# A change to a kernel

A Trainium2 kernel in raw Bass for eight cores. Each change is traced through the code before it is run; then its result is given, and at the end why.

## The inputs

From the reference program:

~~~python
D_MODEL = 1024
BATCH = 8
SEQ = 8192
DEPTH = 1
DEC_BATCH = 32
DEC_SEQ = 2048
PAST_LEN = 128
MIX_WIDTH = D_MODEL
W_A = MIX_WIDTH // 2
W_B = MIX_WIDTH - W_A
HEAD_DIM = 64
N_HEADS_A = W_A // HEAD_DIM
N_HEADS_B = W_B // HEAD_DIM
CONV_A = 3
CONV_B = 31
RMS_EPS = 1e-6
LN_EPS = 1e-5
IN_COLS = 4 * W_A + 3 * W_B
SPLITS = (W_A, 2 * W_A, 3 * W_A, 4 * W_A, 4 * W_A + W_B, 4 * W_A + 2 * W_B)
kernel_name = "hybrid_gated_conv_conformer_encoder"
def setup_inputs(seed: int = 0) -> dict:
    key = jax.random.key(seed)
    ks = jax.random.split(key, 16)
    f32 = jnp.float32
    D = D_MODEL
    x_prompt = jax.random.normal(ks[0], (BATCH, SEQ, D), f32)
    x_sample = jax.random.normal(ks[1], (DEC_BATCH, DEC_SEQ, D), f32)
    c_prompt = jax.random.normal(ks[2], (BATCH, D), f32)
    c_sample = jax.random.normal(ks[3], (DEC_BATCH, D), f32)
    norm_g = 1.0 + 0.02 * jax.random.normal(ks[4], (DEPTH, D), f32)
    w_ada = jax.random.normal(ks[5], (DEPTH, D, 3 * D), f32) * (D ** -0.5)
    b_ada = 0.02 * jax.random.normal(ks[6], (DEPTH, 3 * D), f32)
    w_in = jax.random.normal(ks[7], (DEPTH, D, IN_COLS), f32) * (D ** -0.5)
    conv_a_w = jax.random.normal(ks[8], (DEPTH, CONV_A, W_A), f32) * (CONV_A ** -0.5)
    conv_b_w = jax.random.normal(ks[9], (DEPTH, CONV_B, W_B), f32) * (CONV_B ** -0.5)
    conv_b_b = 0.02 * jax.random.normal(ks[10], (DEPTH, W_B), f32)
    ln_g = 1.0 + 0.02 * jax.random.normal(ks[11], (DEPTH, W_B), f32)
    ln_b = 0.02 * jax.random.normal(ks[12], (DEPTH, W_B), f32)
    w_out = jax.random.normal(ks[13], (DEPTH, MIX_WIDTH, D), f32) * (MIX_WIDTH ** -0.5)
    final_g = 1.0 + 0.02 * jax.random.normal(ks[14], (D,), f32)
    return {"x_prompt": x_prompt, "x_sample": x_sample, "c_prompt": c_prompt, "c_sample": c_sample,
            "norm_g": norm_g, "w_ada": w_ada, "b_ada": b_ada, "w_in": w_in,
            "conv_a_w": conv_a_w, "conv_b_w": conv_b_w, "conv_b_b": conv_b_b,
            "ln_g": ln_g, "ln_b": ln_b, "w_out": w_out, "final_g": final_g}
~~~

## The kernel

This version passes the check below. Parts that the changes do not touch are left out, as marked.

~~~python
import contextlib
import numpy as np
import concourse.bass as bass
import concourse.mybir as mybir
from concourse.bass_utils import run_bass_kernel_spmd
F32 = mybir.dt.float32
BF16 = mybir.dt.bfloat16
AF = mybir.ActivationFunctionType
ALU = mybir.AluOpType
D = 1024
NT = 512
WA_ = 512
# ... lines 13 to 15 left out
NQ = 8
UW = NT + 32
XW = NT + 4 * (NQ - 1)
RMS_EPS = 1e-6
LN_EPS = 1e-5
N_CORES = 8
SEQ_TILES = (16, 4, 4, 4, 4)
class Tracker:
    ENGINES = ("tensor", "vector", "scalar", "gpsimd", "sync")
    def __init__(self, nc, stack):
        self.nc = nc
        self.stack = stack
        self.sems = {}
        self.count = {}
        self.streams = {e: [] for e in self.ENGINES}
        self.waited = {e: {} for e in self.ENGINES}
        self.lastw = {}
        self.readers = {}
# ... lines 34 to 37 left out
        for e in ("tensor", "vector", "scalar", "gpsimd"):
            self._sem(e)
    def _sem(self, key):
        if key not in self.sems:
            self.nsem += 1
            self.sems[key] = self.stack.enter_context(self.nc.semaphore("sm%d" % self.nsem))
            self.count[key] = 0
        return self.sems[key]
    def _need(self, eng, evs):
        need = {}
        for ev in evs:
            if ev is None:
                continue
            k, v = ev
            if v > need.get(k, 0):
                need[k] = v
        for k, v in need.items():
            if self.waited[eng].get(k, 0) >= v:
                continue
            self.waited[eng][k] = v
            sem = self.sems[k]
            self.streams[eng].append(lambda e, sem=sem, v=v: e.wait_ge(sem, v))
    def _deps(self, eng, reads, writes):
        evs = []
        for b in reads:
            evs.append(self.lastw.get(b))
        for b in writes:
            evs.append(self.lastw.get(b))
            evs.extend(self.readers.get(b, ()))
        return evs
    def _touch(self, reads, writes):
        self.clock += 1
        for b in reads:
            self.touch[b] = self.clock
        for b in writes:
            self.touch[b] = self.clock
    def op(self, eng, fn, reads=(), writes=(), signal=True):
        self._touch(reads, writes)
        self._need(eng, self._deps(eng, reads, writes))
        self.pending[eng].append((tuple(reads), tuple(writes)))
        if signal:
            self.count[eng] += 1
            v = self.count[eng]
            sem = self.sems[eng]
            self.streams[eng].append(lambda e, fn=fn, sem=sem: fn(e).then_inc(sem, 1))
            ev = (eng, v)
            for rs, ws in self.pending[eng]:
                for b in rs:
                    self.readers.setdefault(b, []).append(ev)
                for b in ws:
                    self.lastw[b] = ev
                    self.readers[b] = []
            self.pending[eng] = []
        else:
            self.streams[eng].append(lambda e, fn=fn: fn(e))
    def dma(self, eng, fn, reads=(), writes=(), semkey=None):
        self._touch(reads, writes)
        self._sem(semkey)
        self._need(eng, self._deps(eng, reads, writes))
        self.count[semkey] += 16
        v = self.count[semkey]
        sem = self.sems[semkey]
        self.streams[eng].append(lambda e, fn=fn, sem=sem: fn(e).then_inc(sem, 16))
        ev = (semkey, v)
        for b in reads:
            self.readers.setdefault(b, []).append(ev)
        for b in writes:
            self.lastw[b] = ev
            self.readers[b] = []
        return ev
    def emit(self):
        with self.nc.Block() as block:
            for name in self.ENGINES:
                stream = self.streams[name]
                if not stream:
                    continue
                def body(e, stream=stream):
                    for f in stream:
                        f(e)
                getattr(block, name)(body)
class Ring:
    def __init__(self, name, bufs, tracker):
        self.name, self.bufs, self.t = name, bufs, tracker
        self.pinned = set()
    def next(self, pin=False):
        cands = [j for j in range(len(self.bufs)) if j not in self.pinned]
        j = min(cands, key=lambda j: self.t.touch.get((self.name, j), -1 + 0.001 * j))
        self.t.clock += 1
        self.t.touch[(self.name, j)] = self.t.clock
        if pin:
            self.pinned.add(j)
        return self.bufs[j], (self.name, j)
    def unpin(self, key):
        self.pinned.discard(key[1])
def build_nc(seq_tiles=SEQ_TILES):
    nseq = len(seq_tiles)
    ntiles = sum(seq_tiles)
    tile_seq, tile_first, tile_last = [], [], []
# ... lines 136 to 145 left out
    bada_d = nc.dram_tensor("b_ada", [1, 3 * D], F32, kind="ExternalInput").ap()
# ... lines 147 to 152 left out
    wout_d = nc.dram_tensor("w_out", [D, D], F32, kind="ExternalInput").ap()
    fg_d = nc.dram_tensor("fg", [1, D], F32, kind="ExternalInput").ap()
    y_d = nc.dram_tensor("y", [ntiles * NT, D], F32, kind="ExternalOutput").ap()
    gate_d = nc.dram_tensor("gate_scratch", [nseq, D], F32).ap()
    with contextlib.ExitStack() as st:
        def sb(name, shape, dt):
            return st.enter_context(nc.sbuf_tensor(name, shape, dt))
        def ps(name, shape, dt):
            return st.enter_context(nc.psum_tensor(name, shape, dt))
        T = Tracker(nc, st)
        w_in_sb = sb("w_in_sb", [128, 8, INC], BF16)
        w_out_sb = sb("w_out_sb", [128, 8, D], BF16)
        WC = sb("WC", [128, 4, 4, NQ, 32], BF16)
# ... lines 166 to 169 left out
        ident = sb("ident", [128, 128], BF16)
        identf = sb("identf", [128, 128], F32)
        Cm = sb("Cm", [128, 128], F32)
        ones = sb("ones", [128, 8], F32)
# ... lines 174 to 176 left out
        scT = sb("scT", [128, 8, nseq], F32)
        ngT = sb("ngT_sb", [128, 8], F32)
        caT = sb("caT_sb", [128, 4 * KA], F32)
        cbb = sb("cbb_sb", [128, 4], F32)
        lng = sb("lng_sb", [128, 4], F32)
        lnb = sb("lnb_sb", [128, 4], F32)
        cbs = sb("cbs", [128, 4], F32)
# ... lines 184 to 199 stand in the diff
        rsA = sb("rsA", [128, 4], F32)
# ... lines 201 to 207 stand in the diff
        def mk_ident(t, key):
            T.op("gpsimd", lambda e: e.memset(t[:], 0.0), writes=[key])
            T.op("gpsimd", lambda e: e.affine_select(out=t[:], in_=t[:], compare_op=ALU.not_equal, fill=1.0,
                                                     base=0, pattern=[[-1, 128]], channel_multiplier=1),
                 reads=[key], writes=[key])
        wcnt = {"n": 0}
        def load_w_block(kind, blk):
            for kc in range(8):
                load_w_piece(kind, blk, kc)
        def load_w_piece(kind, blk, kc):
            if True:
                stg, skey = TP.next()
                if kind == "in":
                    src = win_d[kc * 128:(kc + 1) * 128, blk * NT:(blk + 1) * NT]
# ... lines 222 to 227 left out
                T.dma("sync", lambda e, stg=stg, src=src: e.dma_start(out=stg[:], in_=src), writes=[skey], semkey=("tpl", skey[1]))
# ... lines 229 to 235 left out
        def mk_block(t, key, val, diag=None):
# ... lines 237 to 243 left out
            if diag is not None:
                T.op("gpsimd", lambda e: e.affine_select(out=t[:], in_=t[:], compare_op=ALU.not_equal, fill=diag,
                                                         base=0, pattern=[[-1, 128]], channel_multiplier=1),
                     reads=[key], writes=[key])
# ... lines 248 to 251 left out
        for k4 in range(4):
            T.op("gpsimd", lambda e, k4=k4: e.affine_select(out=dg[:], in_=dg[:], compare_op=ALU.not_equal, fill=0.5,
                                                            base=-32 * k4, pattern=[[-1, 32]], channel_multiplier=1),
                 reads=["dg"], writes=["dg"])
        for i_ in range(2):
            T.op("gpsimd", lambda e, i_=i_: e.memset(u_sb[i_][:], 0.0), writes=[("u", i_)])
        T.op("gpsimd", lambda e: e.memset(ones[:], 1.0), writes=["ones"])
        T.op("gpsimd", lambda e: e.memset(mhalf[:], -0.5), writes=["mhalf"])
        small = [(cT_sb, cT_d.rearrange("(k p) s -> p k s", p=128), "cT"), (ngT, ng_d, "ngT"), (caT, ca_d, "caT"),
# ... lines 261 to 270 stand in the diff
        T.op("vector", lambda e: e.tensor_scalar(out=scT[:], in0=scT[:], scalar1=0.5, scalar2=None, op0=ALU.mult),
             reads=["scT"], writes=["scT"])
        def a_load(i):
            row0 = i * NT
            for sub in range(4):
                xbuf, xkey = XB.next(pin=True)
# ... lines 277 to 288 stand in the diff
            for sub in range(4):
                xbuf, xkey = a_prep.bufs[sub]
                T.op("gpsimd", lambda e, xbuf=xbuf, sub=sub: e.tensor_scalar(out=xs[:, sub, :], in0=xbuf[:], scalar1=rsA[:, sub:sub + 1],
                                                                             scalar2=1.0, op0=ALU.mult, op1=ALU.mult),
                     reads=[xkey, "rsA"], writes=[("xs", sub)])
# ... lines 294 to 300 stand in the diff
            for third in thirds:
                banks[third] = [PB.next(pin=True), PB.next(pin=True)]
            for kc in range(8):
                for third in thirds:
                    xbuf, xkey = XB.next()
                    T.dma("sync", lambda e, xbuf=xbuf, kc=kc, third=third: e.dma_start(
                        out=xbuf[:], in_=wada_d[kc * 128:(kc + 1) * 128, third * D:(third + 1) * D]),
                        writes=[xkey], semkey=("xl", xkey[1]))
                    for h in range(2):
                        bank, bkey = banks[third][h]
                        T.op("tensor", lambda e, bank=bank, xbuf=xbuf, kc=kc, h=h: e.matmul(
                            bank[0:nseq, :], lhsT=scT[:, kc, :], rhs=xbuf[:, h * NT:(h + 1) * NT], start=(kc == 0), stop=False),
                            reads=["scT", xkey], writes=[bkey], signal=(h == 1))
                    between()
            out = {}
            for third in thirds:
                t, key = bstage[third]
                for h in range(2):
                    bank, bkey = banks[third][h]
# ... lines 320 to 322 left out
            for third in thirds:
                mbuf, mkey = XB.next()
                for h in range(2):
                    bank, bkey = banks[third][h]
                    T.op("vector", lambda e, mbuf=mbuf, bank=bank, h=h: e.tensor_copy(
                        out=mbuf[0:nseq, h * NT:(h + 1) * NT], in_=bank[0:nseq, :]), reads=[bkey], writes=[mkey])
                    PB.unpin(bkey)
                out[third] = (mbuf, mkey)
            return out
        first_pieces = [("in", blk, kc) for blk in (5, 4, 0, 2) for kc in range(8)]
        def between():
            for _ in range(2):
                if first_pieces:
                    load_w_piece(*first_pieces.pop(0))
        a_prep(0)
        mb = mod_thirds([0, 1], between)
        while first_pieces:
            load_w_piece(*first_pieces.pop(0))
# ... lines 341 to 346 stand in the diff
        bank_sh, bkey_sh = PB.next()
        bank_sc, bkey_sc = PB.next()
        for kc in range(8):
            T.op("tensor", lambda e, kc=kc: e.transpose(out=bank_sh[:, kc * nseq:(kc + 1) * nseq],
                                                        in_=modbuf[0][0][0:nseq, kc * 128:(kc + 1) * 128],
                                                        identity=identf[0:nseq, 0:nseq]),
                 reads=[modbuf[0][1], "identf"], writes=[bkey_sh], signal=(kc == 7))
        for kc in range(8):
            T.op("tensor", lambda e, kc=kc: e.transpose(out=bank_sc[:, kc * nseq:(kc + 1) * nseq],
                                                        in_=modbuf[1][0][0:nseq, kc * 128:(kc + 1) * 128],
                                                        identity=identf[0:nseq, 0:nseq]),
                 reads=[modbuf[1][1], "identf"], writes=[bkey_sc], signal=(kc == 7))
        T.op("vector", lambda e: e.tensor_copy(out=shT[:].rearrange("p k s -> p (k s)"), in_=bank_sh[:, 0:8 * nseq]),
             reads=[bkey_sh], writes=["shT"])
        for kc in range(8):
            T.op("vector", lambda e, kc=kc: e.tensor_scalar(out=gsT[:, kc, :], in0=bank_sc[:, kc * nseq:(kc + 1) * nseq],
                                                            scalar1=1.0, scalar2=ngT[:, kc:kc + 1], op0=ALU.add, op1=ALU.mult),
                 reads=[bkey_sc, "ngT"], writes=["gsT"])
        bank_cb, bkey_cb = PB.next()
        T.op("tensor", lambda e: e.matmul(bank_cb[:, 0:4], lhsT=Cm[:], rhs=cbb[:], start=True, stop=True),
             reads=["Cm", "cbb"], writes=[bkey_cb])
        T.op("vector", lambda e: e.tensor_copy(out=cbs[:], in_=bank_cb[:, 0:4]), reads=[bkey_cb], writes=["cbs"])
        def build_conv_w():
            for j in range(4):
                T.op("vector" if j % 2 == 0 else "gpsimd", lambda e, j=j: e.tensor_tensor(
                    out=WC[:, j].rearrange("p g q c -> p (g q) c"),
                    in0=wsel[:, j].rearrange("p g q -> p (g q)").unsqueeze(2).to_broadcast([128, 4 * NQ, 32]),
# ... lines 374 to 403 stand in the diff
            for kc in range(8):
                T.op("tensor", lambda e, bank=bank, kc=kc: e.matmul(bank[:], lhsT=w_in_sb[:, kc, col0:col0 + 128], rhs=hT[:, kc, :],
# ... lines 406 to 442 stand in the diff
            T.op("scalar", lambda e, th=th, bank=bank: e.activation(out=th[:], in_=bank[:], func=AF.Silu), reads=[bkey], writes=[tkey])
# ... lines 444 to 455 stand in the diff
            acc, akey = TP.next()
            T.op("vector", lambda e: e.tensor_scalar(out=acc[:], in0=t1[:, j, 0:NT], scalar1=caT[:, j * KA:j * KA + 1], scalar2=None, op0=ALU.mult),
                 reads=[("t1", slot), "caT"], writes=[akey])
            for k in (1, 2):
# ... lines 460 to 467 stand in the diff
            for g in range(4):
                for k4 in range(4):
                    T.dma("sync", lambda e, g=g, k4=k4: e.dma_start(out=X[32 * k4:32 * k4 + 32, :, g, :],
                                                                    in_=u[32 * g:32 * g + 32, :, k4:k4 + XW]),
                          reads=[("u", slot)], writes=[("X", g, k4)], semkey="xfill")
        xkeys = [("X", g, k4) for g in range(4) for k4 in range(4)]
        def conv_b(j):
            bank, bkey = PB.next(pin=True)
            for q in range(NQ):
                for g in range(4):
                    T.op("tensor", lambda e, q=q, g=g: e.matmul(
                        bank[32 * g:32 * g + 32, :], lhsT=WC[:, j, g, q, :], rhs=X[:, j, g, 4 * q:4 * q + NT],
                        start=(q == 0), stop=(q == NQ - 1), tile_position=(0, 32 * g)),
                        reads=[("WC", j)] + xkeys, writes=[bkey], signal=(q == NQ - 1 and g == 3))
            zb, zkey = sqr.next(pin=True)
            T.op("scalar", lambda e: e.activation(out=zb[:], in_=bank[:], func=AF.Copy), reads=[bkey], writes=[zkey])
            return {"j": j, "bank": bank, "bkey": bkey, "zb": zb, "zkey": zkey}
        def ln_center(c):
            bank, zb = c["bank"], c["zb"]
            T.op("tensor", lambda e: e.matmul(bank[:], lhsT=Bn[:], rhs=zb[:], start=False, stop=True, skip_group_check=True),
                 reads=["Bn", c["zkey"]], writes=[c["bkey"]])
            T.op("scalar", lambda e: e.activation(out=zb[:], in_=bank[:], func=AF.Square, bias=cbs[:, c["j"]:c["j"] + 1], scale=1.0),
                 reads=[c["bkey"], "cbs"], writes=[c["zkey"]])
        def ln_var(c):
            zb = c["zb"]
            vb, vkey = PB.next(pin=True)
# ... lines 494 to 521 stand in the diff
                xbuf, xkey = XB.next(pin=True)
                T.dma("sync", lambda e, xbuf=xbuf, r=row0 + sub * 128: e.dma_start(out=xbuf[:], in_=x_d[r:r + 128, :]),
# ... lines 524 to 553 stand in the diff
            while fin:
                d_finish(*fin.pop(0))
        def d_finish(xbuf, xkey, r):
            c = cur["eidx"] % 8
            cur["eidx"] += 1
            jb, jkey = TP.next()
            T.op("scalar", lambda e: e.activation(out=jb[:].bitcast(BF16), in_=xbuf[:], func=AF.Square, accum_out=ssE[:, c:c + 1]),
                 reads=[xkey], writes=[jkey, ("ssE", c)])
            T.op("vector", lambda e: e.tensor_scalar(out=msE[:, c:c + 1], in0=ssE[:, c:c + 1], scalar1=1.0 / D, scalar2=RMS_EPS,
                                                     op0=ALU.mult, op1=ALU.add), reads=[("ssE", c)], writes=[("msE", c)])
            T.op("gpsimd", lambda e: e.tensor_tensor(out=rsE[:, c:c + 1], in0=msE[:, c:c + 1], in1=mhalf[:, 0:1], op=ALU.pow),
                 reads=[("msE", c), "mhalf"], writes=[("rsE", c)])
            T.op("vector", lambda e: e.scalar_tensor_tensor(out=xbuf[:], in0=xbuf[:], scalar=rsE[:, c:c + 1], in1=fg_bc[:],
                                                            op0=ALU.mult, op1=ALU.mult),
                 reads=[xkey, ("rsE", c), "fg_bc"], writes=[xkey])
# ... lines 569 to 633 stand in the diff
def _core_inputs(k, x_prompt, x_sample, c_prompt, c_sample, shared):
    xs4 = x_sample[4 * k:4 * k + 4].reshape(-1, D)
    x = np.concatenate([x_prompt[k], xs4], axis=0)
    cT = np.ascontiguousarray(np.concatenate([c_prompt[k][None], c_sample[4 * k:4 * k + 4]], axis=0).T)
    m = {"x": np.ascontiguousarray(x, dtype=np.float32), "cT": cT.astype(np.float32)}
    m.update(shared)
    return m
def _wsel(w):
    out = np.zeros((4, 32, 4, 4, NQ), np.float32)
    wk = w.reshape(KB, 4, 4, 32)
    for q in range(NQ):
        for k4 in range(4):
            if 4 * q + k4 < KB:
# ... lines 647 to 680 left out
~~~

## The check

Each version is built for the chip and then run in the instruction-level simulator with its race detector on. The run must end, and the outputs must be finite and agree with the reference within bounds. A version can fail by a data race, a semaphore race, a deadlock, NaN or inf, wrong values, a read of memory that it has not written, or a refusal by the build. The simulator fills memory that was never written with NaN and refuses most reads of bytes that still belong to an earlier tile.

## Change 1, to the kernel above

~~~diff
--- before.py
+++ after.py
@@ -184,16 +184,16 @@
         gsT = sb("gsT", [128, 8, nseq], F32)
         shT = sb("shT", [128, 8, nseq], F32)
         fg_bc = sb("fg_bc", [128, D], F32)
-        gate_bc = [sb("gate_bc%d" % i, [128, D], F32) for i in range(2)]
+        gate_bc = sb("gate_bc", [128, D], F32)
         xs = sb("xs", [128, 4, D], BF16)
         dmy = sb("dmy", [128, 2], F32)
         hT = sb("hT", [128, 8, NT], BF16)
-        yT = sb("yT", [128, 8, NT], BF16)
+        yT2 = [sb("yT%d" % i, [128, 8, NT], BF16) for i in range(2)]
         u_sb = [sb("u%d" % i, [128, 4, UW], BF16) for i in range(2)]
         X = sb("X", [128, 4, 4, XW], BF16)
         t1_sb = [sb("t1%d" % i, [128, 4, NT + 2], BF16) for i in range(2)]
         ga = sb("ga", [128, 4, NT], BF16)
-        gb = sb("gb", [128, 4, NT], BF16)
+        gb2 = [sb("gb%d" % i, [128, 4, NT], BF16) for i in range(2)]
         sqr = Ring("sq", [sb("sq%d" % i, [128, NT], BF16) for i in range(4)], T)
         ssA = sb("ssA", [128, 4], F32)
         msA = sb("msA", [128, 4], F32)
@@ -201,7 +201,7 @@
         ssE = sb("ssE", [128, 8], F32)
         msE = sb("msE", [128, 8], F32)
         rsE = sb("rsE", [128, 8], F32)
-        XB = Ring("xb", [sb("xb%d" % i, [128, D], F32) for i in range(8)], T)
+        XB = Ring("xb", [sb("xb%d" % i, [128, D], F32) for i in range(6)], T)
         TP = Ring("tp", [sb("tp%d" % i, [128, NT], F32) for i in range(5)], T)
         PB = Ring("pb", [ps("pb%d" % i, [128, NT], F32) for i in range(8)], T)
         cur = {"eidx": 0}
@@ -261,10 +261,13 @@
                  (wsel, wsel_d.rearrange("p (j g q) -> p j g q", j=4, g=4), "wsel"), (cbb, cbb_d, "cbb"), (lng, lng_d, "lng"), (lnb, lnb_d, "lnb")]
         for t, d, key in small:
             T.dma("sync", lambda e, t=t, d=d: e.dma_start(out=t[:], in_=d), writes=[key], semkey=("ld", key))
-        bstage = [(fg_bc, "fg_bc"), (gate_bc[0], ("gate_bc", 0)), (gate_bc[1], ("gate_bc", 1))]
-        for q, (t, key) in enumerate(bstage):
-            T.dma("sync", lambda e, t=t, q=q: e.dma_start(out=t[0:1, :], in_=bada_d[0:1, q * D:(q + 1) * D]),
-                  writes=[key], semkey=("ldb", q))
+        bstage = [(fg_bc, "fg_bc"), (gate_bc, "gate_bc"), (gate_bc, "gate_bc")]
+        def load_bias(third):
+            t, key = bstage[third]
+            T.dma("sync", lambda e: e.dma_start(out=t[0:1, :], in_=bada_d[0:1, third * D:(third + 1) * D]),
+                  writes=[key], semkey=("ldb", third))
+        load_bias(0)
+        load_bias(1)
         T.op("scalar", lambda e: e.activation(out=thc[:], in_=cT_sb[:], func=AF.Tanh, scale=0.5), reads=["cT"], writes=["thc"])
         T.op("vector", lambda e: e.scalar_tensor_tensor(out=scT[:], in0=thc[:], scalar=1.0, in1=cT_sb[:], op0=ALU.add, op1=ALU.mult),
              reads=["thc", "cT"], writes=["scT"])
@@ -277,12 +280,11 @@
                 T.dma("sync", lambda e, xbuf=xbuf, r=row0 + sub * 128: e.dma_start(out=xbuf[:], in_=x_d[r:r + 128, :]),
                       writes=[xkey], semkey=("xl", xkey[1]))
                 a_prep.bufs[sub] = (xbuf, xkey)
-        def a_compute(i):
-            for sub in range(4):
-                xbuf, xkey = a_prep.bufs[sub]
-                T.op("scalar", lambda e, xbuf=xbuf, sub=sub: e.activation(out=xs[:, sub, :], in_=xbuf[:], func=AF.Square,
-                                                                          accum_out=ssA[:, sub:sub + 1]),
-                     reads=[xkey], writes=[("xs", sub), "ssA"])
+        def a_square(i, sub):
+            xbuf, xkey = a_prep.bufs[sub]
+            T.op("scalar", lambda e: e.activation(out=xs[:, sub, :], in_=xbuf[:], func=AF.Square, accum_out=ssA[:, sub:sub + 1]),
+                 reads=[xkey], writes=[("xs", sub), "ssA"])
+        def a_scale(i):
             T.op("vector", lambda e: e.tensor_scalar(out=msA[:], in0=ssA[:], scalar1=1.0 / D, scalar2=RMS_EPS, op0=ALU.mult, op1=ALU.add),
                  reads=["ssA"], writes=["msA"])
             T.op("gpsimd", lambda e: e.tensor_tensor(out=rsA[:], in0=msA[:], in1=mhalf[:], op=ALU.pow), reads=["msA", "mhalf"], writes=["rsA"])
@@ -294,7 +296,9 @@
                 XB.unpin(xkey)
         def a_prep(i):
             a_load(i)
-            a_compute(i)
+            for sub in range(4):
+                a_square(i, sub)
+            a_scale(i)
         a_prep.bufs = [None] * 4
         def mod_thirds(thirds, between):
             banks = {}
@@ -341,6 +345,7 @@
         modbuf = [mb[0], mb[1], None]
         T.dma("sync", lambda e: e.dma_start(out=fg_bc[:], in_=fg_d.partition_broadcast(128)), writes=["fg_bc"], semkey="ld_fg")
         def gate_part():
+            load_bias(2)
             g = mod_thirds([2], lambda: None)[2]
             T.dma("sync", lambda e: e.dma_start(out=gate_d, in_=g[0][0:nseq, :]), reads=[g[1]], writes=["gate_d"], semkey="st_gate")
             load_gate(0)
@@ -374,30 +379,22 @@
                     in1=dg[:].unsqueeze(1).to_broadcast([128, 4 * NQ, 32]), op=ALU.mult),
                      reads=["dg", "wsel"], writes=[("WC", j)])
         def load_gate(s):
-            g = gate_bc[s % 2]
-            T.dma("sync", lambda e, g=g, s=s: e.dma_start(out=g[:], in_=gate_d[s:s + 1, :].partition_broadcast(128)),
-                  reads=["gate_d"], writes=[("gate_bc", s % 2)], semkey=("ld_gate", s % 2))
+            T.dma("sync", lambda e: e.dma_start(out=gate_bc[:], in_=gate_d[s:s + 1, :].partition_broadcast(128)),
+                  reads=["gate_d"], writes=["gate_bc"], semkey="ld_gate")
         def a_T(i):
             for kc in range(8):
                 a_T_group(i, kc)
         def a_T_group(i, kc):
             s = tile_seq[i]
-            if True:
-                bk, pkey = PB.next()
-                pt = bk[:].bitcast(BF16)[:, 0:NT]
-                for sub in range(4):
-                    T.op("tensor", lambda e, pt=pt, sub=sub, kc=kc: e.transpose(out=pt[:, sub * 128:(sub + 1) * 128],
-                                                                                in_=xs[:, sub, kc * 128:(kc + 1) * 128],
-                                                                                identity=ident[:]),
-                         reads=[("xs", sub), "ident"], writes=[pkey], signal=(sub == 3))
-                if kc % 2 == 0:
-                    T.op("scalar", lambda e, pt=pt, kc=kc, s=s: e.activation(out=hT[:, kc, :], in_=pt, func=AF.Identity,
-                                                                            scale=gsT[:, kc, s:s + 1], bias=shT[:, kc, s:s + 1]),
-                         reads=[pkey, "gsT", "shT"], writes=[("hT", kc)])
-                else:
-                    T.op("vector", lambda e, pt=pt, kc=kc, s=s: e.tensor_scalar(out=hT[:, kc, :], in0=pt, scalar1=gsT[:, kc, s:s + 1],
-                                                                               scalar2=shT[:, kc, s:s + 1], op0=ALU.mult, op1=ALU.add),
-                         reads=[pkey, "gsT", "shT"], writes=[("hT", kc)])
+            bk, pkey = PB.next()
+            pt = bk[:].bitcast(BF16)[:, 0:NT]
+            for sub in range(4):
+                T.op("tensor", lambda e, sub=sub: e.transpose(out=pt[:, sub * 128:(sub + 1) * 128],
+                                                              in_=xs[:, sub, kc * 128:(kc + 1) * 128], identity=ident[:]),
+                     reads=[("xs", sub), "ident"], writes=[pkey], signal=(sub == 3))
+                T.op("vector", lambda e: e.tensor_scalar(out=hT[:, kc, :], in0=pt, scalar1=gsT[:, kc, s:s + 1],
+                                                     scalar2=shT[:, kc, s:s + 1], op0=ALU.mult, op1=ALU.add),
+                 reads=[pkey, "gsT", "shT"], writes=[("hT", kc)])
         hT_keys = [("hT", kc) for kc in range(8)]
         def mm1(col0):
             bank, bkey = PB.next()
@@ -406,37 +403,33 @@
                                                                     start=(kc == 0), stop=(kc == 7)),
                      reads=[("w_in", col0 // NT), ("hT", kc)], writes=[bkey], signal=(kc == 7))
             return bank, bkey
-        def b1(i):
-            slot = i % 2
-            u, t1 = u_sb[slot], t1_sb[slot]
-            for j in range(4):
-                bank, bkey = mm1(2560 + j * 128)
-                th, tkey = TP.next()
-                T.op("scalar", lambda e, th=th, bank=bank: e.activation(out=th[:], in_=bank[:], func=AF.Tanh, scale=0.5),
-                     reads=[bkey], writes=[tkey])
-                bank2, bkey2 = mm1(2048 + j * 128)
-                T.op("vector", lambda e, th=th, bank2=bank2, j=j: e.scalar_tensor_tensor(
-                    out=u[:, j, 15:15 + NT], in0=th[:], scalar=1.0, in1=bank2[:], op0=ALU.add, op1=ALU.mult),
-                    reads=[tkey, bkey2], writes=[("u", slot)])
-            for j in range(4):
-                bank, bkey = mm1(0 + j * 128)
-                ain, akey = TP.next()
-                T.op("scalar", lambda e, ain=ain, bank=bank: e.activation(out=ain[:], in_=bank[:], func=AF.Copy), reads=[bkey], writes=[akey])
-                bank2, bkey2 = mm1(1024 + j * 128)
-                T.op("vector", lambda e, ain=ain, bank2=bank2, j=j: e.tensor_tensor(out=t1[:, j, 1:1 + NT], in0=bank2[:], in1=ain[:], op=ALU.mult),
-                     reads=[akey, bkey2], writes=[("t1", slot)])
-            up, t1p = u_sb[1 - slot], t1_sb[1 - slot]
+        def glu(i, j):
+            u = u_sb[i % 2]
+            bank, bkey = mm1(2560 + j * 128)
+            th, tkey = TP.next()
+            T.op("scalar", lambda e: e.activation(out=th[:], in_=bank[:], func=AF.Tanh, scale=0.5), reads=[bkey], writes=[tkey])
+            bank2, bkey2 = mm1(2048 + j * 128)
+            T.op("vector", lambda e: e.scalar_tensor_tensor(out=u[:, j, 15:15 + NT], in0=th[:], scalar=1.0, in1=bank2[:],
+                                                            op0=ALU.add, op1=ALU.mult),
+                 reads=[tkey, bkey2], writes=[("u", i % 2)])
+        def halo(i, bufs, name, n):
+            cur_, prv = bufs[i % 2], bufs[1 - i % 2]
+            ck, pk = (name, i % 2), (name, 1 - i % 2)
             if tile_first[i]:
-                T.op("gpsimd", lambda e: e.memset(u[:, :, 0:15], 0.0), writes=[("u", slot)])
-                T.op("gpsimd", lambda e: e.memset(t1[:, :, 0:1], 0.0), writes=[("t1", slot)])
+                T.op("gpsimd", lambda e: e.memset(cur_[:, :, 0:n], 0.0), writes=[ck])
             else:
-                T.op("gpsimd", lambda e: e.tensor_copy(out=u[:, :, 0:15], in_=up[:, :, NT:NT + 15]), reads=[("u", 1 - slot)], writes=[("u", slot)])
-                T.op("gpsimd", lambda e: e.tensor_copy(out=up[:, :, NT + 15:NT + 30], in_=u[:, :, 15:30]), reads=[("u", slot)], writes=[("u", 1 - slot)])
-                T.op("gpsimd", lambda e: e.tensor_copy(out=t1[:, :, 0:1], in_=t1p[:, :, NT:NT + 1]), reads=[("t1", 1 - slot)], writes=[("t1", slot)])
-                T.op("gpsimd", lambda e: e.tensor_copy(out=t1p[:, :, NT + 1:NT + 2], in_=t1[:, :, 1:2]), reads=[("t1", slot)], writes=[("t1", 1 - slot)])
+                T.op("gpsimd", lambda e: e.tensor_copy(out=prv[:, :, NT + n:NT + 2 * n], in_=cur_[:, :, n:2 * n]), reads=[ck], writes=[pk])
+                T.op("gpsimd", lambda e: e.tensor_copy(out=cur_[:, :, 0:n], in_=prv[:, :, NT:NT + n]), reads=[pk], writes=[ck])
             if tile_last[i]:
-                T.op("gpsimd", lambda e: e.memset(u[:, :, NT + 15:NT + 30], 0.0), writes=[("u", slot)])
-                T.op("gpsimd", lambda e: e.memset(t1[:, :, NT + 1:NT + 2], 0.0), writes=[("t1", slot)])
+                T.op("gpsimd", lambda e: e.memset(cur_[:, :, NT + n:NT + 2 * n], 0.0), writes=[ck])
+        def t1_group(i, j):
+            t1 = t1_sb[i % 2]
+            bank, bkey = mm1(j * 128)
+            ain, akey = TP.next()
+            T.op("scalar", lambda e: e.activation(out=ain[:], in_=bank[:], func=AF.Copy), reads=[bkey], writes=[akey])
+            bank2, bkey2 = mm1(1024 + j * 128)
+            T.op("vector", lambda e: e.tensor_tensor(out=t1[:, j, 1:1 + NT], in0=bank2[:], in1=ain[:], op=ALU.mult),
+                 reads=[akey, bkey2], writes=[("t1", i % 2)])
         def b2_a(j):
             bank, bkey = mm1(1536 + j * 128)
             th, tkey = TP.next()
@@ -444,12 +437,10 @@
             bank2, bkey2 = mm1(512 + j * 128)
             T.op("vector", lambda e, th=th, bank2=bank2, j=j: e.tensor_tensor(out=ga[:, j, :], in0=bank2[:], in1=th[:], op=ALU.mult),
                  reads=[tkey, bkey2], writes=[("ga", j)])
-        def gbuf(i, j):
-            return gb[:, j, :], ("gb", j)
         def b2_b(i, j):
-            gdst, gkey = gbuf(i, j)
+            gb = gb2[i % 2]
             bank, bkey = mm1(3072 + j * 128)
-            T.op("scalar", lambda e, bank=bank: e.activation(out=gdst, in_=bank[:], func=AF.Silu), reads=[bkey], writes=[gkey])
+            T.op("scalar", lambda e: e.activation(out=gb[:, j, :], in_=bank[:], func=AF.Silu), reads=[bkey], writes=[("gb", i % 2, j)])
         def conv_a(i, j):
             slot = i % 2
             t1 = t1_sb[slot]
@@ -460,8 +451,8 @@
                 T.op("vector", lambda e, k=k: e.scalar_tensor_tensor(out=acc[:], in0=t1[:, j, k:k + NT], scalar=caT[:, j * KA + k:j * KA + k + 1],
                                                                    in1=acc[:], op0=ALU.mult, op1=ALU.add),
                      reads=[("t1", slot), "caT", akey], writes=[akey])
-            T.op("vector", lambda e: e.tensor_tensor(out=yT[:, j, :], in0=acc[:], in1=ga[:, j, :], op=ALU.mult),
-                 reads=[akey, ("ga", j)], writes=[("yT", j)])
+            T.op("vector", lambda e: e.tensor_tensor(out=yT2[slot][:, j, :], in0=acc[:], in1=ga[:, j, :], op=ALU.mult),
+                 reads=[akey, ("ga", j)], writes=[("yT", slot, j)])
         def x_fill(i):
             slot = i % 2
             u = u_sb[slot]
@@ -494,28 +485,25 @@
             T.op("tensor", lambda e: e.matmul(vb[:], lhsT=Bm[:], rhs=zb[:], start=True, stop=True), reads=["Bm", c["zkey"]], writes=[vkey])
             c["vb"], c["vkey"] = vb, vkey
             sqr.unpin(c["zkey"])
-        def ln_pair(ti, cs):
-            T.op("scalar", lambda e: e.activation(out=dmy[:, 0:1], in_=ones[:, 0:1], func=AF.Ln), reads=["ones"], writes=["dmy0"])
-            for c in cs:
-                r, rkey = TP.next(pin=True)
-                c["r"], c["rkey"] = r, rkey
-                T.op("scalar", lambda e, r=r, vb=c["vb"]: e.activation(out=r[:], in_=vb[:], func=AF.Ln, bias=LN_EPS, scale=1.0), reads=[c["vkey"]], writes=[rkey])
-                PB.unpin(c["vkey"])
-                T.op("scalar", lambda e, r=r: e.activation(out=r[:], in_=r[:], func=AF.Exp, scale=-0.5), reads=[rkey], writes=[rkey])
-            T.op("scalar", lambda e: e.activation(out=dmy[:, 1:2], in_=ones[:, 0:1], func=AF.Silu), reads=["ones"], writes=["dmy1"])
-            for c in cs:
-                T.op("vector", lambda e, r=c["r"], bank=c["bank"], j=c["j"]: e.scalar_tensor_tensor(
-                    out=r[:], in0=bank[:], scalar=cbs[:, j:j + 1], in1=r[:], op0=ALU.add, op1=ALU.mult),
-                     reads=[c["bkey"], c["rkey"], "cbs"], writes=[c["rkey"]])
-                PB.unpin(c["bkey"])
-            for c in cs:
-                T.op("scalar", lambda e, r=c["r"], j=c["j"]: e.activation(out=r[:], in_=r[:], func=AF.Silu, scale=lng[:, j:j + 1], bias=lnb[:, j:j + 1]),
-                     reads=[c["rkey"], "lng", "lnb"], writes=[c["rkey"]])
-            for c in cs:
-                gsrc, gkey = gbuf(ti, c["j"])
-                T.op("gpsimd", lambda e, r=c["r"], j=c["j"], gsrc=gsrc: e.tensor_tensor(out=yT[:, 4 + j, :], in0=r[:], in1=gsrc, op=ALU.mult),
-                     reads=[c["rkey"], gkey], writes=[("yT", 4 + c["j"])])
-                TP.unpin(c["rkey"])
+        def ln_rstd(c):
+            vb, bank, j = c["vb"], c["bank"], c["j"]
+            r, rkey = TP.next()
+            T.op("scalar", lambda e: e.activation(out=r[:], in_=vb[:], func=AF.Ln, bias=LN_EPS, scale=1.0), reads=[c["vkey"]], writes=[rkey])
+            PB.unpin(c["vkey"])
+            T.op("scalar", lambda e: e.activation(out=r[:], in_=r[:], func=AF.Exp, scale=-0.5), reads=[rkey], writes=[rkey])
+            T.op("vector", lambda e: e.scalar_tensor_tensor(out=bank[:], in0=bank[:], scalar=cbs[:, j:j + 1], in1=r[:], op0=ALU.add, op1=ALU.mult),
+                 reads=[rkey, "cbs"], writes=[c["bkey"]])
+        def ln_out(ti, c):
+            bank, j = c["bank"], c["j"]
+            gb, yT = gb2[ti % 2], yT2[ti % 2]
+            r, rkey = TP.next()
+            T.op("scalar", lambda e: e.activation(out=r[:], in_=bank[:], func=AF.Silu, scale=lng[:, j:j + 1], bias=lnb[:, j:j + 1]),
+                 reads=[c["bkey"], "lng", "lnb"], writes=[rkey])
+            PB.unpin(c["bkey"])
+            T.op("gpsimd", lambda e: e.tensor_tensor(out=yT[:, 4 + j, :], in0=r[:], in1=gb[:, j, :], op=ALU.mult),
+                 reads=[rkey, ("gb", ti % 2, j)], writes=[("yT", ti % 2, 4 + j)])
+        def table_of(func, col):
+            T.op("scalar", lambda e: e.activation(out=dmy[:, col:col + 1], in_=ones[:, 0:1], func=func), reads=["ones"], writes=["dmy%d" % col])
         def d_loads(i):
             row0 = i * NT
             for sub in range(4):
@@ -524,30 +512,26 @@
                       writes=[xkey], semkey=("xl", xkey[1]))
                 d_loads.bufs[sub] = (xbuf, xkey)
         d_loads.bufs = [None] * 4
-        def stage_d(i, nxt=None):
-            s = tile_seq[i]
-            g = gate_bc[s % 2]
-            gkey = ("gate_bc", s % 2)
+        def stage_d(i, hooks):
+            yT = yT2[i % 2]
             row0 = i * NT
             fin = []
             for sub in range(4):
                 xbuf, xkey = d_loads.bufs[sub]
                 for h in range(2):
-                    if nxt is not None and sub < 2:
-                        a_T_group(nxt, (sub * 2 + h) * 2)
-                        a_T_group(nxt, (sub * 2 + h) * 2 + 1)
                     bank, bkey = PB.next()
                     for kc in range(8):
                         T.op("tensor", lambda e, bank=bank, kc=kc, sub=sub, h=h: e.matmul(
                             bank[:], lhsT=yT[:, kc, sub * 128:(sub + 1) * 128], rhs=w_out_sb[:, kc, h * NT:(h + 1) * NT],
                             start=(kc == 0), stop=(kc == 7)),
-                            reads=[("yT", kc), ("w_out", h)], writes=[bkey], signal=(kc == 7))
+                            reads=[("yT", i % 2, kc), ("w_out", h)], writes=[bkey], signal=(kc == 7))
                     tmp, tkey = TP.next()
-                    T.op("vector", lambda e, tmp=tmp, bank=bank, h=h: e.tensor_tensor(out=tmp[:], in0=bank[:], in1=g[:, h * NT:(h + 1) * NT], op=ALU.mult),
-                         reads=[bkey, gkey], writes=[tkey])
+                    T.op("vector", lambda e, tmp=tmp, bank=bank, h=h: e.tensor_tensor(out=tmp[:], in0=bank[:], in1=gate_bc[:, h * NT:(h + 1) * NT], op=ALU.mult),
+                         reads=[bkey, "gate_bc"], writes=[tkey])
                     T.op("gpsimd", lambda e, tmp=tmp, xbuf=xbuf, h=h: e.tensor_tensor(out=xbuf[:, h * NT:(h + 1) * NT], in0=tmp[:],
                                                                                       in1=xbuf[:, h * NT:(h + 1) * NT], op=ALU.add),
                          reads=[tkey, xkey], writes=[xkey])
+                    hooks.get(sub * 2 + h, lambda: None)()
                 fin.append((xbuf, xkey, row0 + sub * 128))
                 if len(fin) > 1:
                     d_finish(*fin.pop(0))
@@ -569,65 +553,93 @@
             T.dma("sync", lambda e: e.dma_start(out=y_d[r:r + 128, :], in_=xbuf[:]),
                   reads=[xkey], writes=[("ydram", xkey[1])], semkey=("xst", xkey[1]))
             XB.unpin(xkey)
-        a_T(0)
-        for i in range(ntiles + 1):
-            cur_ok = i < ntiles
-            prev_ok = i >= 1
-            pend = None
-            if cur_ok:
-                if tile_first[i] and tile_seq[i] > 0:
-                    load_gate(tile_seq[i])
-                b1(i)
-                if i == 0:
-                    build_conv_w()
-                    for blk in (3, 1, 6):
-                        load_w_block("in", blk)
-                if i + 1 < ntiles:
-                    a_load(i + 1)
-                if i == 0:
-                    load_w_block("out", 0)
-                    load_w_block("out", 1)
-            if prev_ok:
-                x_fill(i - 1)
-                d_loads(i - 1)
-                conv_a(i - 1, 0)
-                conv_a(i - 1, 1)
-                c0 = conv_b(0)
-                c1 = conv_b(1)
-                ln_center(c0)
-                c2 = conv_b(2)
-                ln_center(c1)
-                ln_var(c0)
-                c3 = conv_b(3)
-                ln_center(c2)
-                ln_var(c1)
-                conv_a(i - 1, 2)
-                conv_a(i - 1, 3)
-                ln_pair(i - 1, [c0, c1])
-            if cur_ok:
-                b2_a(0)
-            if prev_ok:
+        def conv_phase(k, nxt):
+            tg = [] if nxt is None else list(range(8))
+            def tr(n):
+                for _ in range(n):
+                    if tg:
+                        a_T_group(nxt, tg.pop(0))
+            if k is None:
+                tr(8)
+                return {}, None
+            tr(2)
+            c0 = conv_b(0)
+            tr(2)
+            c1 = conv_b(1)
+            ln_center(c0)
+            table_of(AF.Ln, 0)
+            tr(2)
+            c2 = conv_b(2)
+            ln_center(c1)
+            ln_var(c0)
+            tr(2)
+            c3 = conv_b(3)
+            ln_rstd(c0)
+            ln_center(c2)
+            ln_var(c1)
+            def h0():
+                ln_rstd(c1)
                 ln_center(c3)
                 ln_var(c2)
+            def h1():
+                ln_rstd(c2)
+                ln_var(c3)
+            def h2():
+                ln_rstd(c3)
+                table_of(AF.Silu, 1)
+            return {0: h0, 1: h1, 2: h2}, (k, [c0, c1, c2, c3])
+        a_T(0)
+        left = None
+        for i in range(ntiles + 2):
+            cur_ok = i < ntiles
+            if i + 1 < ntiles:
+                a_load(i + 1)
+            for j in range(4):
+                if cur_ok:
+                    glu(i, j)
+                if left is not None:
+                    ln_out(left[0], left[1][j])
+            left = None
             if cur_ok:
-                b2_a(1)
-            if prev_ok:
-                ln_var(c3)
-                ln_pair(i - 1, [c2, c3])
-            if cur_ok and i + 1 < ntiles:
-                a_compute(i + 1)
+                halo(i, u_sb, "u", 15)
+            if 1 <= i <= ntiles:
+                x_fill(i - 1)
+            if i == 0:
+                build_conv_w()
+                for blk in (6, 3, 1):
+                    load_w_block("in", blk)
+                load_w_block("out", 0)
+                load_w_block("out", 1)
             if cur_ok:
-                b2_a(2)
-                b2_a(3)
                 for j in range(4):
+                    t1_group(i, j)
+                    if i + 1 < ntiles:
+                        a_square(i + 1, j)
+                if i + 1 < ntiles:
+                    a_scale(i + 1)
+                halo(i, t1_sb, "t1", 1)
+            if i >= 2:
+                if tile_first[i - 2] and tile_seq[i - 2] > 0:
+                    load_gate(tile_seq[i - 2])
+                d_loads(i - 2)
+            for j in range(4):
+                if cur_ok:
                     b2_b(i, j)
+                if j < 2 and 1 <= i <= ntiles:
+                    conv_a(i - 1, j)
+            for j in range(4):
+                if cur_ok:
+                    b2_a(j)
+                if j < 2 and 1 <= i <= ntiles:
+                    conv_a(i - 1, 2 + j)
+            hooks, left = conv_phase(i - 1 if 1 <= i <= ntiles else None, i + 1 if i + 1 < ntiles else None)
             if i == 0:
                 gate_part()
-            nxt = i + 1 if i + 1 < ntiles else None
-            if prev_ok:
-                stage_d(i - 1, nxt)
-            elif nxt is not None:
-                a_T(nxt)
+            if i >= 2:
+                stage_d(i - 2, hooks)
+            else:
+                for k in sorted(hooks):
+                    hooks[k]()
         T._need("sync", [(k, v) for k, v in T.count.items() if isinstance(k, tuple) and k[0] == "xst"])
         T.emit()
     return nc
~~~

### Trace

1. Hunks in order.
 - Buffers: one `gate_bc`; `yT2`, `gb2` doubled; XB goes from 8 to 6.
 - `load_bias(third)` replaces the bias loop; `gate_part` calls `load_bias(2)`.
 - `a_compute` splits into `a_square` and `a_scale`.
 - `load_gate` uses the single buffer and key.
 - `a_T_group`: closures, the scalar path dropped, one vector evacuation.
 - `b1` splits into `glu`, `halo`, `t1_group`; `b2_b` and `conv_a` index by slot.
 - `ln_pair` becomes `ln_rstd` (writes the PSUM bank), `ln_out`, `table_of`.
 - `stage_d` takes hooks.
 - New `conv_phase`; the main loop runs `ntiles + 2` trips, with stage D two tiles behind.

2. Space. Removed per partition: one `gate_bc` (4096 B) and two xb (8192 B). Added: yT (8192 B) and gb (4096 B). 12288 against 12288, so there is no growth.

3. Bias sharing. Is the third-1 bias overwritten early? `load_bias(2)` writes key "gate_bc" through `T.dma`, which waits on recorded readers. It is issued inside `gate_part`, after `mod_thirds([0, 1], ...)`. The lines that add the bias are left out; the printed order shows no overlap. `load_gate(0)` follows `mod_thirds([2], ...)`.

4. Gate order. At trip i, `load_gate(tile_seq[i - 2])` precedes `stage_d(i - 2)`, and `stage_d(i - 3)` was issued a trip earlier. Its vector ops list "gate_bc" in reads, so the load waits for them.

5. XB with 6 buffers. `a_load(i + 1)` pins 4; `a_scale` unpins them before `d_loads(i - 2)` pins 4; `d_finish` unpins those by the end of the trip. The peak is 4, leaving 2. At trip 0 `gate_part` runs after `a_scale(1)`, with none pinned.

6. PB pins. Conv banks c0..c3 take 4. vb(c0) is pinned at `ln_var(c0)` and dropped in `ln_rstd(c0)` before `ln_var(c1)`; h0 and h1 repeat that. The peak is 5 of 8, so `stage_d` always has a candidate. `ln_out` unpins the conv banks next trip.

7. Slots, at trip i=5. `ln_out` for tile 3 reads gb slot 1 and writes yT slot 1 before `b2_b(5, j)` overwrites gb slot 1. `conv_a(4, ·)` writes yT slot 0, while `stage_d(3)` reads slot 1. `ga` is single: `conv_a(4,0)` and `conv_a(4,1)` come before `b2_a(0)`; `conv_a(4,2)` comes after `b2_a(0)` and `conv_a(4,3)` after `b2_a(1)`, while `b2_a(2)` and `b2_a(3)` come later still. Each `ga[j]` of tile 4 is read before it is rewritten.

8. Halo. `prv[:, :, NT + n:NT + 2 * n]` takes the current head; `cur_[:, :, 0:n]` takes the previous tail. The ranges with n=15 are 527..541 and 512..526, disjoint and inside width 544. For t1, n=1 gives columns 513 and 512 in width 514. `x_fill(i - 1)` follows `halo(i, u_sb, ...)`; on the last trip with a fill (i=32) the tail came from the `tile_last` memset.

9. `a_T_group`. By indentation, `T.op("vector", lambda e: e.tensor_scalar(out=hT[:, kc, :], in0=pt, ...` stands at the depth of the transpose, inside `for sub in range(4)`. In the version before, the evacuation stood after that loop. So per kc the order is now transpose 0, vector, transpose 1, vector, transpose 2, vector, transpose 3, vector.

10. Does the Tracker order the vector read after transpose 0? The transpose has `signal=(sub == 3)`, so for sub=0 `op` takes the else branch: it only appends `fn(e)`, with no increment, and the write stays in `pending["tensor"]`. `lastw[pkey]` is not updated. The vector op's `_deps` then finds the older `lastw` of that bank, or None, and emits no wait for this transpose.

11. First trip, `a_T(0)`, kc=0. Banks used so far: four in `mod_thirds` (0..3), then `bank_sh` 4, `bank_sc` 5, `bank_cb` 6, provided the left-out lines take none. `PB.next()` then gives bank 7, with no earlier writer. The vector op's waits cover gsT and shT only, and "hT" 0 has no reader. Before it, vector copies `cbs` after the cb matmul; on TensorE transpose 0 follows that same matmul. Nothing orders the transpose's write to bank 7 and the vector's read of columns 0:512.

12. Is it ordered from the other side? Transpose 1 writes pkey, and `readers[pkey]` now holds the vector event, so transpose 1 waits for vector read 0. That orders later transposes behind the read, but not transpose 0 before it. Vector read 1 is likewise unordered with transpose 1, and 2 with 2. Only sub=3 signals, and only the fourth vector op waits properly.

13. Consequences. The fourth vector op rewrites all of `hT[:, kc, :]` from a complete bank, and in-order matmuls wait for that last event, so the final values would be right if the collision had no effect. The Trainium skill's PSUM page says engines on one bank and quadrant at once raise `PSUM_COLLISION` and are not arbitrated. A second consequence is that read 0 covers columns 128:512 of bank 7, which no transpose has yet written; this yields NaN in hT that is later overwritten. There is no circular wait: vector read 0 waits on no transpose of its group.

14. Remaining places. `ln_rstd` takes one PSUM tensor input plus an SBUF r and writes fp32 to PSUM, which is legal. `ln_out` gives gpsimd SBUF operands only. `hooks` is empty at i=ntiles+1, and at i=1 the hooks run in sorted order. These add no fault.

15. Weighing. The unordered TensorE write and VectorE read of one PSUM bank occurs in every group, from the first, on any schedule. The unwritten columns read by the same instruction are a companion symptom, with NaN that does not persist in hT. The race detector is expected to report the pair first.

Verdict before the run: it fails with a data race (chance of passing: 3 in 100).

### Result

The version read memory that it had not written, or went out of bounds.

~~~text
RuntimeError: Attempt to read data for psum tensor pb7 (id: 8) accessed memory that's partially uninitialized
~~~

## Trying a fix

Steps 9 to 13 found the fault. `pb7` is the bank of step 11, and the partially uninitialized part is its columns 128:512, which `in0=pt` reads after transpose 0. One repair is to issue the evacuation once, after the signalling transpose; signalling each transpose alone would leave those columns unwritten.

~~~diff
--- before.py
+++ after.py
@@ -393,5 +393,5 @@
                                                               in_=xs[:, sub, kc * 128:(kc + 1) * 128], identity=ident[:]),
                      reads=[("xs", sub), "ident"], writes=[pkey], signal=(sub == 3))
-                T.op("vector", lambda e: e.tensor_scalar(out=hT[:, kc, :], in0=pt, scalar1=gsT[:, kc, s:s + 1],
+            T.op("vector", lambda e: e.tensor_scalar(out=hT[:, kc, :], in0=pt, scalar1=gsT[:, kc, s:s + 1],
                                                      scalar2=shT[:, kc, s:s + 1], op0=ALU.mult, op1=ALU.add),
                  reads=[pkey, "gsT", "shT"], writes=[("hT", kc)])
~~~

With the vector op after the loop, `lastw[pkey]` holds the event of the fourth transpose, and in-order TensorE completion covers the other three, so all 512 columns are written before the read. The patch adds no buffer or pin. The remaining risk is a fault hidden in the new order: the shared `xfill` count at trip 2 is ordered through `halo`, which follows the vector wait for the whole fill. The left-out bias lines remain a small risk. Chance of passing: 90 in 100.

The patched version passed the check.

The run confirms that the fault is gone and that no fault from the risks in the forecast showed; the patched version was not run on a chip. The patch cures the fault: one evacuation per `kc` follows all four transposes, with no wait beyond what the data needs. It gives up no part of the change. Step 11 named bank 7 on the proviso that the left-out lines take no bank; the message, which names `pb7` as partially uninitialized, bears it out.

## Why change 1 failed

The check itself decides the case: it refuses a read of memory that the version has not written, even where the result is rewritten later. Before the change the evacuation stood after the loop, behind the transpose with `signal=(sub == 3)`.

On a chip the unwritten columns alone would do no lasting harm. The missing wait could: the Trainium skill's PSUM page gives status 1004 for such a collision. That is not run.

The trace in hindsight. Step 15 went wrong: it called the unwritten columns "a companion symptom" and ranked the unordered pair first. Steps 9 to 12 had the right lines, the right bank and the right waits.

Step 12 already showed that transpose 1 waits for read 0. This makes the unwritten 384 columns certain. Nothing was checked to support the claim that the race detector would report first.

Step 13 treated the read as producing NaN that "is later overwritten". It assumed that the simulator lets such a read go on, although the check lists a read of unwritten memory as a failure in itself.

The race named in the trace is real by the Tracker's code. The patched version does not have it, since its vector op waits for the signalling transpose.

To carry over. When a consumer moves into the loop that fills its PSUM bank piece by piece, compare the width it reads with what has been written by its first trip. If a later producer waits for that read and nothing has written those columns of the bank before, the unwritten part is certain and is a failure in itself, beside any race at the same place.
